# A change to a kernel

A Trainium2 kernel in raw Bass. Each change is traced through the code before it is run; then its result is given, and at the end why.

## The inputs

From the reference program:

~~~python
D_MODEL = 1024
BATCH = 1
SEQ = 256
DEPTH = 2
DEC_BATCH = 8
DEC_SEQ = 1
PAST_LEN = 1024
PAGE_SIZE = 128
PLE_DIM = 256
SSD_EXPAND = 2
SSD_D_INNER = SSD_EXPAND * D_MODEL
SSD_HEADDIM = 64
SSD_HEADS = SSD_D_INNER // SSD_HEADDIM
SSD_GROUPS = 4
SSD_HPG = SSD_HEADS // SSD_GROUPS
SSD_STATE = 128
SSD_CONV = 4
SSD_CHUNK = 128
SSD_CONV_DIM = SSD_D_INNER + 2 * SSD_GROUPS * SSD_STATE
SSD_IN_DIM = SSD_D_INNER + SSD_CONV_DIM + SSD_HEADS
NSA_HEADS = 16
NSA_KV_HEADS = 4
NSA_REP = NSA_HEADS // NSA_KV_HEADS
NSA_HEAD_DIM = D_MODEL // NSA_HEADS
NSA_BLOCK = 64
NSA_TOP_BLOCKS = 16
NSA_WINDOW = 512
NSA_QBLK = 16
NSA_KV_SLOTS = 4
NSA_IN_DIM = NSA_HEADS * NSA_HEAD_DIM + 6 * NSA_KV_HEADS * NSA_HEAD_DIM + 3 * NSA_HEADS
N_EXPERTS = 16
N_EXPERT_GROUPS = 4
EXPERTS_PER_GROUP = N_EXPERTS // N_EXPERT_GROUPS
MOE_TOP_K = 2
D_FF_EXPERT = 512
N_SSD_LAYERS = (DEPTH + 1) // 2
N_NSA_LAYERS = DEPTH // 2
DEEPNORM_ALPHA = (2.0 * DEPTH) ** 0.25
LN_EPS = 1e-5
~~~

The reference program's inputs, by name, type and shape:

~~~text
x_prompt: float32 [1, 256, 1024]
x_sample: float32 [8, 1, 1024]
state_ssm: float32 [1, 8, 32, 64, 128]
state_conv: float32 [1, 8, 3, 3072]
cache_kv: float32 [1, 80, 128, 4, 4, 64]
cache_win: float32 [1, 8, 512, 2, 4, 64]
page_table: int32 [8, 8]
p_prompt: float32 [2, 1, 256, 256]
p_sample: float32 [2, 8, 1, 256]
ssd_w_in: float32 [1, 1024, 5152]
ssd_conv_w: float32 [1, 4, 3072]
ssd_conv_b: float32 [1, 3072]
ssd_dt_bias: float32 [1, 32]
ssd_a_log: float32 [1, 32]
ssd_d: float32 [1, 32]
ssd_norm_g: float32 [1, 2048]
ssd_w_out: float32 [1, 2048, 1024]
nsa_w_in: float32 [1, 1024, 2608]
nsa_pos_w: float32 [1, 2, 64, 4]
nsa_w_out: float32 [1, 1024, 1024]
ln1_g: float32 [2, 1024]
ln1_b: float32 [2, 1024]
ln2_g: float32 [2, 1024]
ln2_b: float32 [2, 1024]
router_w: float32 [1024, 16]
router_bias: float32 [16]
moe_w_gate: float32 [2, 16, 1024, 512]
moe_w_up: float32 [2, 16, 1024, 512]
moe_w_down: float32 [2, 16, 512, 1024]
ple_proj: float32 [2, 256, 1024]
ple_gate: float32 [2, 1024, 1024]
~~~

## The kernel

This version passes the check below. Parts that the changes do not touch are left out, as marked.

~~~python
from contextlib import ExitStack
import numpy as np
import concourse.bass as bass
from concourse import mybir
F32 = mybir.dt.float32
I32 = mybir.dt.int32
ALU = mybir.AluOpType
ACT = mybir.ActivationFunctionType
AX = mybir.AxisListType
P = 128
D = 1024
KD = D // P
SEQ = 256
DB = 8
T = SEQ + DB
QT = SEQ // P
DI, HD, NH, NG, NS, NCONV = 2048, 64, 32, 4, 128, 4
CD = DI + 2 * NG * NS
JX = DI // P
JC = CD // P
AH, AKV, REP, BLK, WIN, PAST, PAGE = 16, 4, 4, 64, 512, 1024, 128
NPG = PAST // PAGE
NBP = PAST // BLK
# ... lines 24 to 26 left out
CH = 4096
# ... lines 28 to 30 left out
class Chain:
    def __init__(self, sem):
        self.sem, self.n = sem, 0
    def __call__(self, eng, ins):
        self.n += 1
        ins.then_inc(self.sem, 1)
        eng.wait_ge(self.sem, self.n)
def trunk(nc, I, O):
    root = ExitStack()
    with root:
        def sem(name):
            return root.enter_context(nc.semaphore(name))
# ... lines 43 to 46 left out
        ident = keep("ident", [P, P])
# ... lines 48 to 55 left out
        wb = keep("pos_softmax", [P, 4, BLK])
        wst = keep("pos_stat", [P, 4])
        kcd = keep("cmp_dec", [P, 4, DB, NBP])
        ptab = keep("page_table", [1, DB * NPG], I32)
        iotaT, tokid = keep("token_numbers", [P, T]), keep("token_ids", [P, 3])
        dve_step, act_step, pool_step = (Chain(sem(n)) for n in ("dve_step", "act_step", "pool_step"))
        ld_const, ld_u = sem("ld_const"), [sem(f"ld_unit{n}") for n in range(8)]
        ld_chunk = [sem("ld_chunk0"), sem("ld_chunk1")]
        chunk_count = [0, 0]
        stored = sem("stored")
        n_stored = [0]
        chunk = [ring[:, 1, c * CH:(c + 1) * CH] for c in range(3)]
        def load_chunk(sp, c, src):
            sp.dma_start(chunk[c][:, 0:src.shape[1]], src).then_inc(ld_chunk[c], 16)
        def store(eng, dst, src):
            n_stored[0] += 16
            eng.dma_start(dst, src).then_inc(stored, 16)
        proj_done, proj_taken = sem("proj_done"), sem("proj_taken")
        x_rows = [nc.dram_tensor(f"x_rows{L}", [T, D], F32, kind="Internal").ap() for L in range(2)]
        def load_unit(sp, L, n, dst):
# ... lines 76 to 82 stand in the diff
            return sp.value_load(ptab[0:1, i:i + 1], min_val=0, max_val=I["cmp_pages"].shape[0] - 1)
        def load_cmp(sp, b):
# ... lines 85 to 90 stand in the diff
        router_sems = [sem("r_" + n) for n in ("log", "sig", "turn", "gate", "rank", "slots", "xtr", "xtok", "idx", "tok", "rows", "got", "over", "row0", "row1")]
        ple_sems = [sem("e_" + n) for n in ("ld", "done", "sig", "out", "proj", "pre")]
        moe_sems = [sem("m_" + n) for n in ("gather", "packed", "gate_up", "silu", "hid", "turned", "ht", "down", "ys", "scatter", "acc")]
        over_sems = [[sem(f"over{L}_{n}") for n in ("ld", "dve", "pe", "act")] for L in range(2)]
# ... lines 95 to 98 left out
        with ExitStack() as ssd:
# ... lines 100 to 108 left out
            with ExitStack() as st:
# ... lines 110 to 118 left out
                NT = JC + 1
                taken = lambda m: 2 * (m + 1)
                nchunk = (NT + 3) // 4
                with nc.Block() as block:
                    @block.sync
                    def _(sp):
                        sp.dma_start(xT[:], I["xT"].rearrange("(k p) t -> p k t", p=P)).then_inc(ld_x, 16)
                        for c in range(nchunk):
# ... lines 127 to 129 left out
                            if c == 0:
                                for dst, name in ((convp[:], "conv_params"), (taps[:, :, 0:3, :], "conv_state"),
# ... lines 132 to 135 left out
                                    sp.dma_start(dst, I[name]).then_inc(ld_const, 16)
                                sp.dma_start(wb[:], I["pos_w"]).then_inc(ld_pos, 16)
                                sp.dma_start(ptab[:], I["page_table"]).then_inc(ld_pos, 16)
# ... lines 139 to 145 left out
                    def _(pe):
                        pe.wait_ge(ld_x, 16)
                        for m in range(NT):
# ... lines 149 to 153 left out
                            M = P if m < NT - 1 else NH
                            wc = chunk[s][:, 0:KD * (512 if m < NT - 1 else NH)].rearrange("p (k n) -> p k n", k=KD)
# ... lines 156 to 209 left out
            with ExitStack() as st:
# ... lines 211 to 246 left out
                with nc.Block() as block:
# ... lines 248 to 316 left out
                    def _(pe):
                        tr = nc.tensor.transpose
# ... lines 319 to 501 left out
            with ExitStack() as st:
# ... lines 503 to 505 left out
                o_done, o_taken, d0, t0 = proj_done, proj_taken, JC + 1, 2 * JC + 1
                base = [c * 16 for c in chunk_count]
                with nc.Block() as block:
# ... lines 509 to 524 left out
                    def _(pe):
# ... lines 526 to 531 left out
                        for m in range(KD):
# ... lines 533 to 537 left out
                            wc = chunk[c % 2].rearrange("p (k n) -> p k n", k=JX)
# ... lines 539 to 597 left out
        CAP = 64
        def tail(L, out=None):
            ld_p, e_done, e_sig, e_out, e_proj, e_pre = ple_sems
# ... lines 601 to 605 left out
            with ExitStack() as st:
# ... lines 607 to 655 left out
                with nc.Block() as block:
                    @block.sync
                    def _(sp):
                        sp.dma_start(pT, I["pT"][L].rearrange("(k p) t -> p k t", p=P)).then_inc(ld_p, 16)
                        sp.dma_start(wple, I["ple_proj"][L].rearrange("p (k n) -> p k n", k=2)).then_inc(ld_p, 16)
# ... lines 661 to 672 left out
                        def over_load(e):
                            sp.wait_ge(o_dve, NDV * e + 1)
                            for w, name in enumerate(("moe_w_gate", "moe_w_up", "moe_w_down")):
                                src = I[name][bass.ds(NE * L + e, 1)].rearrange("a p n -> (a p) n")
# ... lines 677 to 679 left out
                        sp.wait_ge(down_done, n1 + NP2)
                        overflow(sp, over_load)
                        if L == 0:
                            load_cmp(sp, 0)
# ... lines 684 to 692 stand in the diff
                                store(sp, out[:, m:m + 2, :], xT[:, m:m + 2, :])
                    @block.tensor
                    def _(pe):
                        tr, mm = nc.tensor.transpose, nc.tensor.matmul
# ... lines 697 to 776 left out
                        def turn(i):
                            pe.wait_ge(hid_ok, n1 + i + 1)
                            if i >= 1:
                                pe.wait_ge(acc_ok, n8 + 8 * (i - 1) + 5)
                            for f in range(NF):
                                last = tr(ob[0][:, f * P:(f + 1) * P], hid[:, f * P:(f + 1) * P], ident[:])
                            last.then_inc(turned, 1)
# ... lines 784 to 839 left out
                        for m in range(KD):
# ... lines 841 to 845 left out
                            wc = unit(n).rearrange("p (k n) -> p k n", k=KD)
# ... lines 847 to 852 left out
                    def _(act):
                        A_ = nc.scalar.activation
# ... lines 855 to 919 left out
                    def _(dve):
# ... lines 921 to 933 left out
                        i1 = V.tensor_tensor(e4, si, sj, ALU.is_equal)
# ... lines 935 to 960 left out
                        for q0, q1, n in ((0, 2, P), (2, 3, DB)):
                            pk = hb[0][0:n, q0 * NE:q1 * NE].rearrange("p (q e) -> p q e", e=NE)
                            i1 = V.tensor_tensor(slot[0:n, q0:q1, :], pk, insel[0:n, q0:q1, :], ALU.mult)
# ... lines 964 to 969 left out
                        def slot_gates(i, n, bank):
                            V.tensor_copy(idxi[:, i:i + n], bank[:, 0:17 * n].rearrange("p (i c) -> p i c", c=17)[:, :, 0]).then_inc(r_tok, 1)
                            V.tensor_copy(idxf[:, i:i + n], bank[:, 0:17 * n].rearrange("p (i c) -> p i c", c=17)[:, :, 0])
                            for h in range(2):
                                r, c = slice(64 * h, 64 * h + 64), 1 + 2 * i + h
                                src = bank[r, c:c + 1] if n == 1 else bank[r, 3:3 + 19 * n].rearrange("p (i c) -> p i c", c=19)[:, :, h]
                                i1 = V.tensor_copy(gcol[r, i:i + n], src)
                            dve_step(dve, i1)
                        onehot(0, 2)
                        for q0, q1, n in ((0, 2, P), (2, 3, DB)):
                            pk = hb[0][0:n, q0 * NE:q1 * NE].rearrange("p (q e) -> p q e", e=NE)
                            i1 = V.tensor_scalar(gover[0:n, q0:q1, :], pk, CAP + 0.5, None, ALU.is_gt)
# ... lines 982 to 992 left out
                        def add(i):
                            for d in range(KD):
# ... lines 995 to 997 left out
                                V.tensor_tensor(acc[:, d, :], acc[:, d, :], sc_bank[d % 4][:, 0:T], ALU.add).then_inc(acc_ok, 1)
                        for i in range(NP2):
# ... lines 1000 to 1006 left out
                            else:
                                dve.wait_ge(r_idx, 2 * L + 2)
                                slot_gates(1, NP2 - 1, ob[1])
                                for j in range(NP2):
                                    i1 = scatter_gates(j)
                                i1.then_inc(r_tok, 1)
# ... lines 1013 to 1015 left out
                        def over_add(e):
                            dve.wait_ge(o_dve, NDV * e + 1)
                            V.tensor_scalar(gox, gto[:], ident[0:NE, bass.ds(e, 1)], None, ALU.mult).then_inc(o_dve, 1)
# ... lines 1019 to 1023 left out
                            for d in range(KD):
                                dve.wait_ge(o_pe, NPE * e + NF + d + 2)
                                V.tensor_tensor(acc[:, d, :], acc[:, d, :], ob[0][:, 0:T], ALU.add).then_inc(o_dve, 1)
                        dve.wait_ge(acc_ok, n8 + 8 * NP2)
                        overflow(dve, over_add, zero_row, lambda: dve.wait_ge(o_dve, 1 + NDV * NE))
                        V.memset(cmax[:], 0.0).then_inc(r_over, 1)
                        ln_b.dve(dve)
                        for m in range(KD):
# ... lines 1032 to 1037 stand in the diff
                return nsa.enter_context(nc.sbuf_tensor(name, shape, dt))
            qT = sb("q_T", [P, KD, T])
            kvT = sb("kv_T", [P, KVT, T])
            oT = sb("o_T", [P, KD, T])
# ... lines 1042 to 1052 left out
            pc = sb("cmp_probs", [P, QT, AH, 4])
            pst = sb("cmp_stat", [P, QT, AH])
            pct = sb("cmp_probs_T", [4 * AH, SEQ])
# ... lines 1056 to 1063 left out
            ss, sw = sb("s_sel", [P, PAST + 1]), sb("s_win", [P, WIN + 1])
            sc, pcn, nb, tmp = sb("s_cmp", [P, NBP]), sb("p_cmp", [P, NBP]), sb("block_bias", [P, NBP]), sb("imp_tmp", [P, NBP])
            nmx, sums, rcp, ex_ = sb("d_negmax", [P, 3]), sb("d_sum", [P, 3]), sb("d_rcp", [P, 3]), sb("excluded", [P, 2])
            pnd = sb("p_new_diag", [P, 2, DB])
            ptd = sb("d_probs_T", [P, 12, P])
            k18 = sb("d_small_keys", [P, 2, DB, 2 + NBP])
            pcd, pnt = sb("d_pcmp_T", [NBP, P]), sb("d_pnew_T", [DB, 2, P])
            ctmp = ss[:, 0:4 * SEQ].rearrange("p (a t) -> p a t", a=4)
            qbd = chunk[2][:, 0:2 * DB * 144].rearrange("p (a c) -> p a c", a=2)
            od = chunk[2][:, 2 * DB * 144:2 * DB * 144 + 512]
# ... lines 1074 to 1088 stand in the diff
                sem("u_" + n) for n in ("score", "soft", "exp", "wgt", "scaled", "tr", "pts", "pv", "ot"))
            k18_ok, gl_ok, s_small, s_half, imp_in, imp_ok, imp_read, win_read, to_exp, exped, p_ok, t_ok, t_taken, o_head, o_turned = (
                sem("d_" + n) for n in ("k18", "gl", "s_small", "s_half", "imp_in", "imp", "imp_read", "win_read", "to_exp", "exped", "p", "t", "tk",
                                        "o_head", "o_turned"))
# ... lines 1093 to 1096 left out
            def load_kv(sp, j):
                s = KV_SLOT[j]
                for g in range(4):
                    if j < 4:
                        b, table, first = 2 * g + j % 2, "ksel_pages", 4 * (j // 2)
                    elif j < 6:
                        sp.dma_start(kv_buf[s][:, g * 1024:(g + 1) * 1024].rearrange("p (c t) -> p c t", c=2), I["kwin"][2 * g + j - 4]).then_inc(ld_kv[s], 16)
                        continue
                    elif (j - 6) % 3 == 2:
                        sp.dma_start(kv_buf[s][:, g * 1024:(g + 1) * 1024].rearrange("p (a c) -> p a c", a=4), I["vwin"][2 * g + (j - 6) // 3]).then_inc(ld_kv[s], 16)
                        continue
                    else:
                        b, table, first = 2 * g + (j - 6) // 3, "vsel_pages", 4 * ((j - 6) % 3)
                    pages = [page_number(sp, b * NPG + first + q) for q in range(4)]
                    for q in range(4):
                        src = I[table][bass.ds(pages[q], 1)].rearrange("a p c -> (a p) c")
                        sp.dma_start(kv_buf[s][:, (4 * g + q) * 256:(4 * g + q + 1) * 256], src).then_inc(ld_kv[s], 16)
# ... lines 1114 to 1119 stand in the diff
                    for b in range(3, DB):
                        sp.wait_ge(c_used, b - 2)
                        load_cmp(sp, b)
                    for j in range(3):
                        sp.wait_ge(c_used, 6 + j)
                        load_kv(sp, j)
                    sp.wait_ge(tile_done, d0 + 20)
                    load_kv(sp, 3)
                    sp.wait_ge(tile_done, d0 + 21)
# ... lines 1129 to 1149 stand in the diff
                        nc.gpsimd.tensor_scalar(s[:, 0:P], s[:, 0:P], wgt[:, u % 6, 0:1], None, ALU.mult).then_inc(scaled, 1)
                        nc.gpsimd.tensor_scalar(s[:, P:3 * P], s[:, P:3 * P], wgt[:, u % 6, 1:2], None, ALU.mult).then_inc(scaled, 1)
                @block.tensor
                def _(pe):
                    tr, mm = nc.tensor.transpose, nc.tensor.matmul
                    for m in range(NT):
                        c, s = m // 4, (m // 4) % 2
                        if m % 4 == 0:
                            pe.wait_ge(ld_chunk[s], n_base[s] + 16 * (c // 2 + 1))
                        if m >= 8:
                            pe.wait_ge(tile_taken, t0 + m - 7)
                        M = P if m < NT - 1 else 3 * AH
                        wc = chunk[s][:, 0:KD * (512 if m < NT - 1 else M)].rearrange("p (k n) -> p k n", k=KD)
# ... lines 1163 to 1165 left out
                    def score(pair):
                        i, kt = pair // 2, (K_WIN if pair % 2 else K_SEL) + pair // 8
                        if pair:
                            pe.wait_ge(soft_done, 4 * pair)
# ... lines 1170 to 1175 left out
                    def turn(u):
                        pe.wait_ge(scaled, 2 * u + 2)
                        if u >= 2:
                            pe.wait_ge(pts_ok, u - 1)
                        elif u == 0:
                            pe.wait_ge(vtok_ok, 2)
                        for a in range(3):
                            last = tr(pt[2 + u % 2][:, a * P:(a + 1) * P], sbuf[:, u % 6, a * P:(a + 1) * P], ident[:])
                        last.then_inc(tr_ok, 1)
                    def values(pair):
                        i, v = pair // 2, pair % 2
                        ob = pt[4 + i % 2]
                        if v == 0:
                            if i == 0:
                                pe.wait_ge(pct_ok, 3)
                            if i >= 2:
                                pe.wait_ge(ot_ok, i - 1)
                            mm(ob[:, 0:SEQ], vci[:, i, :], pct[:], start=True, stop=False, skip_group_check=True)
                        pe.wait_ge(pts_ok, 2 * pair + 2)
# ... lines 1195 to 1198 left out
                            vw = slice(v * 256 + (2 * (i // 4) + half) * 64, v * 256 + (2 * (i // 4) + half) * 64 + 64)
                            mm(ob[64 * half:64 * half + 64, P:SEQ], vtok[:, 1, vw], pts[:, half, SEQ:3 * P], start=False, stop=v == 1,
                               skip_group_check=True).then_inc(pv_ok, 1)
                    def dec_keys(j):
# ... lines 1203 to 1209 stand in the diff
                            for g in range(4):
                                q0 = (2 * g + t) * P + 32 * g
                                last = mm(dp[a][32 * g:32 * g + 32, :], qbd[:, p, q0:q0 + 32], k5[:, g, :, p, :], start=t == 0 and p == 0, stop=t == 1 and p == 1)
                        last.then_inc(kv_used, 1)
                    def dec_small():
                        pe.wait_ge(s_half, 1)
                        pe.wait_ge(k18_ok, 1)
                        for t in range(2):
                            for p in range(2):
                                for g in range(4):
                                    q0 = (2 * g + t) * P + 32 * g
                                    mm(dp[0][32 * g:32 * g + 32, 0:2 + NBP], qbd[:, p, q0:q0 + 32], k18[:, p, 2 * g + t, :], start=t == 0 and p == 0, stop=t == 1 and p == 1)
                        pe.wait_ge(gl_ok, 1)
                        mm(dp[0][:, 18:21], gl[:].rearrange("k b h -> k (b h)"), gsel[:], start=True, stop=True).then_inc(s_small, 1)
                    def dec_importance():
                        pe.wait_ge(imp_in, 1)
                        mm(dp[0][:, 32:32 + NBP], g4[:], pcn[:], start=True, stop=True).then_inc(imp_ok, 1)
                    def dec_window(j):
                        t, s = j - 4, KV_SLOT[j]
                        if j == 4:
                            pe.wait_ge(s_half, 2)
                        pe.wait_ge(ld_kv[s], kv_landed(j))
                        k4 = kv_buf[s].rearrange("p (g c t) -> p g c t", g=4, c=2)
                        for p in range(2):
                            for g in range(4):
                                q0 = (2 * g + t) * P + 32 * g
                                last = mm(dp[1][32 * g:32 * g + 32, :], qbd[:, p, q0:q0 + 32], k4[:, g, p, :], start=t == 0 and p == 0, stop=t == 1 and p == 1)
                        last.then_inc(kv_used, 1)
                    def turn_cmp_values(n):
                        if n == 0:
                            pe.wait_ge(imp_read, 1)
                        elif n == 1:
                            pe.wait_ge(win_read, 1)
                        else:
                            pe.wait_ge(t_taken, n - 1)
                        for b in range(2):
                            for p in range(2):
                                last = tr(dp[n % 2][0:NBP, (2 * b + p) * P:(2 * b + p + 1) * P], kcd[:, 2 + p, 2 * n + b, :], ident[:])
# ... lines 1248 to 1255 stand in the diff
                    def turn_small():
                        pe.wait_ge(t_taken, 6)
                        tr(dp[1][0:NBP, 0:P], sc[:], ident[:])
                        tr(dp[1][0:DB, P:2 * P], pnd[:, 0, :], ident[:])
                        tr(dp[1][0:DB, 2 * P:3 * P], pnd[:, 1, :], ident[:]).then_inc(t_ok, 1)
                    def dec_values(j):
                        t, r, s = (j - 6) // 3, (j - 6) % 3, KV_SLOT[j]
                        o = [dp[0][32 * g:32 * g + 32, t * 256:(t + 1) * 256] for g in range(4)]
                        if j == 6:
                            pe.wait_ge(t_taken, 8)
# ... lines 1266 to 1276 left out
                        last.then_inc(kv_used, 1)
# ... lines 1278 to 1305 left out
                    for i in range(KD):
                        if i == 4:
                            pe.wait_ge(vnew_ok, 1)
                        last = tr((pt[5], dp[1])[i // 4][0:64, (i % 4) * P:(i % 4 + 1) * P], vx[:, i * 64:(i + 1) * 64], ident[:])
                    last.then_inc(pre_tr, 1)
                    for pair in range(NU // 2):
                        if pair + 2 < NU // 2:
# ... lines 1313 to 1340 stand in the diff
                        if pair >= 1:
                            values(pair - 1)
                        if 12 <= pair <= 14:
                            dec_values(2 * pair - 17)
                        turn(2 * pair + 1)
# ... lines 1346 to 1348 left out
                def _(act):
                    A_ = nc.scalar.activation
                    for m in range(NT):
                        act.wait_ge(tile_done, d0 + m + 1)
                        if m < KD:
                            A_(qT[:, m, :], pb[m % 8][:, 0:T], ACT.Copy, scale=QS).then_inc(tile_taken, 1)
                        elif m < NT - 1:
                            A_(kvT[:, m - KD, :], pb[m % 8][:, 0:T], ACT.Copy).then_inc(tile_taken, 1)
                        else:
                            A_(gT_[:], pb[m % 8][0:3 * AH, 0:T], ACT.Sigmoid).then_inc(tile_taken, 1)
                        c = (m + 1) // 4 + 1
                        if (m + 1) % 4 == 0 and 2 <= c < nchunk:
                            load_chunk(act, c % 2, I["nsa_w_in"][c] if c < nchunk - 1 else I["nsa_w_gates"])
                    def exps(u):
                        act.wait_ge(soft_done, 2 * u + 2)
                        if u >= 6:
                            act.wait_ge(wgt_ok, u - 5)
# ... lines 1366 to 1381 stand in the diff
                        act.wait_ge(pre_tr, q + 1)
                        A_(vtok[:, q, :], pt[2 + q][:], ACT.Copy).then_inc(vtok_ok, 1)
                    act.wait_ge(cexp_in, 1)
                    A_(pc[:], pc[:], ACT.Exp).then_inc(cexp, 1)
                    exps(2)
                    exps(3)
# ... lines 1388 to 1408 stand in the diff
                @block.vector
# ... lines 1410 to 1427 stand in the diff
                    for p in range(2):
                        for half in range(2):
                            r = slice(64 * half, 64 * half + 64)
                            i1 = V.tensor_copy(qbd[r, p, :].rearrange("q (b c) -> q b c", c=144)[:, :, 8 * p + 4 * half:8 * p + 4 * half + 4],
                                               qT[r, 4 * p:4 * p + 4, SEQ:T].rearrange("q r b -> q b r"))
                    i1.then_inc(q_ok, 1)
                    dve.wait_ge(tile_taken, t0 + KD + 4)
                    for a in range(4):
                        i1 = V.tensor_tensor(ctmp[:, a, :].rearrange("p (n l) -> p n l", l=BLK), kvT[:, a, 0:SEQ].rearrange("p (n l) -> p n l", l=BLK),
                                             wb[:, a:a + 1, :].to_broadcast([P, 4, BLK]), ALU.mult)
                    dve_step(dve, i1)
                    V.tensor_reduce(kc[:].rearrange("p a n -> p (a n)"), ctmp[:].rearrange("p a (n l) -> p (a n) l", l=BLK), AX.X, ALU.add).then_inc(kc_ok, 1)
                    dve.wait_ge(kc_ok, 1)
                    for p in range(2):
                        for half in range(2):
                            r, base = slice(64 * half, 64 * half + 64), 288 * p + 16 * half
                            V.tensor_copy(kcx[r, p, half, :], kc[r, p, :])
                            i1 = V.tensor_copy(vx[r, base:base + 272].rearrange("q (r c) -> q r c", c=68)[:, :, 0:4],
                                               kc[r, 2 + p:3 + p, :].to_broadcast([64, 4, 4]))
                    i1.then_inc(kc_ok, 1)
                    compress(DB - 1)
                    dve.wait_ge(ld_nc, 16 * 11)
                    def soft(u):
# ... lines 1451 to 1456 left out
                        V.tensor_reduce(nm[:, u % 6, 0:1], s[:, 0:P], AX.X, ALU.max, negate=True).then_inc(soft_done, 1)
                        V.tensor_reduce(nm[:, u % 6, 1:2], s[:, P:3 * P], AX.X, ALU.max, negate=True).then_inc(soft_done, 1)
# ... lines 1459 to 1468 left out
                    def take_half(a):
                        dve.wait_ge(kv_used, 2 * a + 2)
                        V.tensor_tensor(ss[:, a * 512:(a + 1) * 512], dp[a][:], biasd[:, a * 512:(a + 1) * 512], ALU.add).then_inc(s_half, 1)
                    def cmp_scores():
# ... lines 1473 to 1477 left out
                        V.tensor_reduce(nmx[:, 0:1], sc[:], AX.X, ALU.max, negate=True).then_inc(to_exp, 1)
                    def cmp_probs():
                        dve.wait_ge(exped, 1)
                        dve_step(dve, V.reciprocal(rcp[:, 0:1], sums[:, 0:1]))
                        V.tensor_scalar(pcn[:], sc[:], rcp[:, 0:1], None, ALU.mult).then_inc(imp_in, 1)
                        dve.wait_ge(imp_in, 1)
                        V.tensor_scalar(sc[:], pcn[:], gd[:, 0:1], None, ALU.mult).then_inc(p_ok, 1)
                    def exclude():
                        dve.wait_ge(imp_ok, 1)
                        V.tensor_copy(tmp[:], dp[0][:, 32:32 + NBP]).then_inc(imp_read, 1)
                        dve.wait_ge(imp_read, 1)
                        dve_step(dve, V.tensor_reduce(ex_[:, 0:1], tmp[:, 1:NBP], AX.X, ALU.min))
                        dve_step(dve, V.tensor_scalar(nb[:], tmp[:], ex_[:, 0:1], None, ALU.is_equal))
                        dve_step(dve, V.tensor_tensor(nb[:], nb[:], idx[:], ALU.mult))
                        dve_step(dve, V.tensor_reduce(ex_[:, 1:2], nb[:, 1:NBP], AX.X, ALU.max))
                        dve_step(dve, V.tensor_scalar(nb[:], idx[:], ex_[:, 1:2], NEG, ALU.is_equal, ALU.mult))
                        s3 = ss[:, 0:PAST].rearrange("p (n l) -> p n l", l=BLK)
                        dve_step(dve, V.tensor_tensor(s3, s3, nb[:].unsqueeze(2).to_broadcast([P, NBP, BLK]), ALU.add))
                        V.tensor_reduce(nmx[:, 1:2], ss[:], AX.X, ALU.max, negate=True).then_inc(to_exp, 1)
                    def window_scores():
                        dve.wait_ge(kv_used, 6)
# ... lines 1499 to 1507 stand in the diff
                        V.tensor_scalar(pnd[:, v - 1, :], mb[:], x[:, x.shape[1] - 1:x.shape[1]], None, ALU.mult).then_inc(p_ok, 1)
                    soft(0)
                    soft(1)
                    dve.wait_ge(pre_tr, 3)
                    V.tensor_copy(gtok[:], dp[0][:, 0:96].rearrange("p (q c) -> p q c", q=QT)).then_inc(gtok_ok, 1)
                    dve.wait_ge(pre_tr, 4)
                    V.tensor_copy(vnew[:], dp[1][0:DB, :]).then_inc(vnew_ok, 1)
# ... lines 1515 to 1522 left out
                    V.tensor_tensor(f(pc), f(pc), bc, ALU.subtract).then_inc(cexp_in, 1)
# ... lines 1524 to 1530 left out
                    dve.wait_ge(gtok_ok, 1)
                    dve_step(dve, V.tensor_tensor(pst[:], pst[:], g3[:, :, :, 0], ALU.mult))
                    V.tensor_tensor(f(pc), f(pc), bc, ALU.mult).then_inc(pc_ok, 1)
# ... lines 1534 to 1536 left out
                    V.tensor_copy(vci[:, 0:4, :], pt[5][0:64, :].rearrange("p (i m) -> p i m", i=4)).then_inc(pct_ok, 1)
                    V.tensor_copy(vci[:, 4:8, :], dp[1][0:64, :].rearrange("p (i m) -> p i m", i=4)).then_inc(pct_ok, 1)
                    for u in range(NU):
                        if u + 4 < NU:
# ... lines 1541 to 1547 stand in the diff
                            for p in range(2):
                                V.tensor_copy(k18[:, p, :, 0:1], kvT[:, K_SEL + p, SEQ:T].unsqueeze(2))
                                V.tensor_copy(k18[:, p, :, 1:2], kvT[:, K_WIN + p, SEQ:T].unsqueeze(2))
                                i1 = V.tensor_copy(k18[:, p, :, 2:2 + NBP], kcd[:, p, :, :])
# ... lines 1552 to 1569 stand in the diff
                            V.tensor_copy(pnt[:], dp[1][0:DB, P:3 * P].rearrange("p (a c) -> p a c", a=2)).then_inc(t_taken, 1)
                        if u >= 7 and (u - 7) % 4 == 0:
                            out_tile((u - 7) // 4)
                    out_tile(KD - 1)
                    dve.wait_ge(o_turned, 1)
                    for p in range(2):
                        for half in range(2):
                            for t in range(2):
                                r, h0 = slice(64 * half, 64 * half + 64), 8 * p + 4 * half
                                V.tensor_copy(oT[r, 4 * p:4 * p + 4, SEQ:T].rearrange("q r (g t) -> q t g r", t=2)[:, t],
                                              dp[1][r, (2 * t + p) * P:(2 * t + p + 1) * P].rearrange("q (g x h) -> q x g h", x=2, h=AH)[:, t, :, h0:h0 + 4])
            chunk_count[0] += (nchunk + 1) // 2
# ... lines 1582 to 1597 stand in the diff
                @block.vector
                def _(dve):
                    for m in range(KD):
                        dve.wait_ge(o_done, d0 + m + 1)
# ... lines 1602 to 1610 stand in the diff
            def _(sp):
                sp.wait_ge(stored, n_stored[0])
def consts():
    c = {}
    r = np.arange(P)
    c["ident"] = np.eye(P, dtype=np.float32)
# ... lines 1617 to 1644 left out
def kernel(x_prompt, x_sample, state_ssm, state_conv, cache_kv, cache_win, page_table, p_prompt, p_sample,
# ... lines 1646 to 1694 left out
    I = {n: nc.dram_tensor("in_" + n, a.shape, mybir.dt.from_np(a.dtype), kind="ExternalInput").ap() for n, a in ins.items()}
# ... lines 1696 to 1709 left out
~~~

## The check

Each version is built for the chip and then run in the instruction-level simulator with its race detector on. The run must end, and the outputs must be finite and agree with the reference within bounds. A version can fail by a data race, a semaphore race, a deadlock, NaN or inf, wrong values, a read of memory that it has not written, or a refusal by the build. The simulator fills memory that was never written with NaN and refuses most reads of bytes that still belong to an earlier tile.

## Change 1, to the kernel above

~~~diff
--- before.py
+++ after.py
@@ -76,7 +76,7 @@
             i, r = n // 6, n % 6
             src = I[("moe_w_gate", "moe_w_up", "moe_w_down")[r // 2]][NE * L + 2 * i + r % 2] if i < NE // 2 else I["ple_gate"][2 * L + r]
             sp.dma_start(dst, src).then_inc(ld_u[n % 8], 16)
-        ld_cmp = [sem(f"ld_cmp{n}") for n in range(3)]
+        ld_cmp, c_used = [sem(f"ld_cmp{n}") for n in range(3)], sem("c_used")
         cmp_slot = lambda b: (b + 2) % 3
         cmp_buffer = lambda b: ring[:, 0, cmp_slot(b) * CH:(cmp_slot(b) + 1) * CH].rearrange("p (n c t) -> p n c t", n=NPG, c=4)
         def page_number(sp, i):
@@ -85,6 +85,12 @@
             pages = [page_number(sp, b * NPG + n) for n in range(NPG)]
             for n in range(NPG):
                 sp.dma_start(cmp_buffer(b)[:, n], I["cmp_pages"][bass.ds(pages[n], 1)].rearrange("a p c t -> (a p) c t")).then_inc(ld_cmp[cmp_slot(b)], 16)
+        def cmp_multiply(eng, b, a):
+            x = cmp_buffer(b)[:, :, a, :].rearrange("p n (c l) -> p n c l", l=BLK)
+            return eng.tensor_tensor(x, x, wb[:, a:a + 1, :].unsqueeze(1).to_broadcast([P, NPG, 2, BLK]), ALU.mult)
+        def cmp_sum(eng, b, a):
+            x = cmp_buffer(b)[:, :, a, :].rearrange("p n (c l) -> p n c l", l=BLK)
+            return eng.tensor_reduce(kcd[:, a, b, :].rearrange("p (n c) -> p n c", c=2), x, AX.X, ALU.add)
         def unit_value(L, n):
             return 16 * (L * (7 if n % 8 < 2 else 6) + n // 8 + 1)
         ln_sems = [sem("ln_" + n) for n in ("mean", "cent", "sq", "var", "sqrt", "norm", "out")]
@@ -684,9 +690,8 @@
                             sp.wait_ge(ln_sems[0], 2 * L + 2)
                             for c in range(2):
                                 load_chunk(sp, c, I["nsa_w_in"][c])
-                            for c in range(2):
-                                sp.wait_ge(e_done, 4 * c + 4)
-                                load_cmp(sp, 1 + c)
+                            sp.wait_ge(e_done, 4)
+                            load_cmp(sp, 1)
                         if out is not None:
                             for m in range(0, KD, 2):
                                 sp.wait_ge(e_out, KD * L + m + 2)
@@ -1032,6 +1037,16 @@
                             dve.wait_ge(e_sig, KD * L + m + 1)
                             dve_step(dve, V.tensor_tensor(sgm[:, m % 2, :], sgm[:, m % 2, :], ple[:, m, :], ALU.mult))
                             V.tensor_tensor(xT[:, m, :], sgm[:, m % 2, :], acc[:, m, :], ALU.add).then_inc(e_out, 1)
+                            if L == 0 and m < 4:
+                                if m == 0:
+                                    dve.wait_ge(ld_cmp[cmp_slot(0)], 16 * NPG)
+                                i1 = cmp_multiply(V, 0, m)
+                                if m == 3:
+                                    dve_step(dve, i1)
+                            elif L == 0:
+                                i1 = cmp_sum(V, 0, m - 4)
+                                if m == 7:
+                                    i1.then_inc(c_used, 1)
         tail(0)
         with ExitStack() as nsa:
             def sb(name, shape, dt=F32):
@@ -1074,15 +1089,16 @@
             pb = [nsa.enter_context(nc.psum_tensor(f"na{i}", [P, 512], F32)) for i in range(8)]
             pt, dp = pb[0:6], pb[6:8]
             kv_buf = [ring[:, 0, n * CH:(n + 1) * CH] for n in range(3)] + chunk[0:2]
-            KV_SLOT = (1, 2, 0, 3, 4, 1, 2, 0, 3, 1, 2, 0)
+            KV_SLOT = (1, 2, 0, 3, 4, 1, 2, 0, 3, 4, 1, 2)
             kv_dmas = lambda j: 4 if j in (4, 5, 8, 11) else 16
             kv_landed = lambda j: sum(16 * kv_dmas(m) for m in range(j + 1) if KV_SLOT[m] == KV_SLOT[j])
             tile_done, tile_taken, d0, t0 = proj_done, proj_taken, JC + 1 + KD, 2 * JC + 1 + KD
             NT = KD + KVT + 1
             nchunk = (NT + 3) // 4
             n_base = [16 * c for c in chunk_count]
-            c_used = sem("c_used")
+            c_mult = sem("c_mult")
             ld_kv, kv_used, q_zero, q_ok, ld_nc = [sem(f"d_ldkv{n}") for n in range(5)], sem("d_kv_used"), sem("d_q_zero"), sem("d_q_ok"), sem("n_ld")
+            ld_wo = [sem("n_ld_wo0"), sem("n_ld_wo1")]
             kc_ok, pre_tr, vtok_ok, gtok_ok, vnew_ok, csc, cexp_in, cexp, pc_ok, pc_tr, pct_ok = (
                 sem("h_" + n) for n in ("kc", "pre_tr", "vtok", "gtok", "vnew", "csc", "cexp_in", "cexp", "pc", "pc_tr", "pct"))
             score_done, soft_done, ex_done, wgt_ok, scaled, tr_ok, pts_ok, pv_ok, ot_ok = (
@@ -1114,6 +1130,7 @@
             with nc.Block() as block:
                 @block.sync
                 def _(sp):
+                    load_cmp(sp, 2)
                     for dst, n in ((dm, "dist_masked"), (cbias, "cmp_bias"), (cmask, "cmp_mask"), (biasd, "bias_dec"), (biasw, "bias_win"), (cbd, "bias_cmp"),
                                    (g4, "same_group"), (idx, "block_idx"), (mb, "batch_mask"), (gmask, "gate_mask"), (gsel, "gate_sel")):
                         sp.dma_start(dst[:], I[n]).then_inc(ld_nc, 16)
@@ -1129,21 +1146,23 @@
                     load_kv(sp, 4)
                     sp.wait_ge(tile_taken, t0 + NT)
                     store(sp, O["kv"], kvT[:])
-                    for j in range(5, 9):
+                    for j in range(5, 12):
                         sp.wait_ge(kv_used, j - 4)
                         load_kv(sp, j)
-                    for j in range(9, 12):
-                        sp.wait_ge(kv_used, j - 3)
-                        load_kv(sp, j)
-                    load_chunk(sp, 1, I["nsa_w_out"][1])
+                    sp.wait_ge(kv_used, 8)
+                    sp.dma_start(kv_buf[0], I["nsa_w_out"][0]).then_inc(ld_wo[0], 16)
                     sp.wait_ge(kv_used, 9)
-                    load_chunk(sp, 0, I["nsa_w_out"][0])
-                    for n in (1, 2, 0):
-                        sp.wait_ge(kv_used, 12 if n == 0 else 9 + n)
+                    sp.dma_start(kv_buf[3], I["nsa_w_out"][1]).then_inc(ld_wo[1], 16)
+                    for n in (1, 2):
+                        sp.wait_ge(kv_used, 10 + n)
                         load_unit(sp, 1, n, kv_buf[n])
                 @block.gpsimd
                 def _(pool):
                     nc.gpsimd.memset(qbd, 0.0).then_inc(q_zero, 1)
+                    for b in range(1, DB):
+                        pool.wait_ge(ld_cmp[cmp_slot(b)], 16 * NPG * (b // 3 + 1))
+                        for a in range(2, 4):
+                            cmp_multiply(nc.gpsimd, b, a).then_inc(c_mult, 1)
                     for u in range(NU):
                         pool.wait_ge(wgt_ok, u + 1)
                         s = sbuf[:, u % 6, :]
@@ -1203,7 +1222,9 @@
                         t, a, s = j % 2, j // 2, KV_SLOT[j]
                         if j == 0:
                             pe.wait_ge(q_ok, 1)
-                            pe.wait_ge(pct_ok, 2)
+                            pe.wait_ge(gtok_ok, 1)
+                        if j == 1:
+                            pe.wait_ge(pct_ok, 3)
                         pe.wait_ge(ld_kv[s], kv_landed(j))
                         k5 = kv_buf[s].rearrange("p (g q c t) -> p g q c t", g=4, q=4, c=2)
                         for p in range(2):
@@ -1248,8 +1269,8 @@
                         last.then_inc(t_ok, 1)
                     def turn_probs(n):
                         pe.wait_ge(t_taken, n + 3)
-                        pe.wait_ge(p_ok, 2 if n < 2 else 3)
-                        x = ss[:, n * 512:(n + 1) * 512] if n < 2 else sw[:, 0:WIN]
+                        pe.wait_ge(p_ok, 2 if n == 0 else 3)
+                        x = ss[:, (n - 1) * 512:n * 512] if n else sw[:, 0:WIN]
                         for a in range(4):
                             last = tr(dp[n % 2][:, a * P:(a + 1) * P], x[:, a * P:(a + 1) * P], ident[:])
                         last.then_inc(t_ok, 1)
@@ -1313,28 +1334,30 @@
                             score(pair + 2)
                         if pair == 0:
                             pe.wait_ge(pc_ok, 1)
-                            pe.wait_ge(gtok_ok, 1)
+                            pe.wait_ge(pct_ok, 2)
                             for q in range(QT):
-                                last = tr(dp[0][0:64, q * P:(q + 1) * P], pc[:, q].rearrange("p h n -> p (h n)"), ident[:])
+                                last = tr(dp[1][0:64, q * P:(q + 1) * P], pc[:, q].rearrange("p h n -> p (h n)"), ident[:])
                             last.then_inc(pc_tr, 1)
-                        if 1 <= pair <= 4:
-                            dec_keys(pair - 1)
-                        if 5 <= pair <= 6:
-                            dec_window(pair - 1)
-                        if pair == 7:
+                        if pair <= 3:
+                            dec_keys(pair)
+                        if pair == 5:
+                            dec_window(4)
+                        if pair == 6:
                             dec_importance()
-                        if 9 <= pair <= 10:
-                            turn_cmp_values(2 * pair - 18)
+                        if 8 <= pair <= 9:
+                            turn_cmp_values(2 * pair - 16)
+                        if 10 <= pair <= 11:
+                            turn_probs(2 * pair - 20)
+                        turn(2 * pair)
+                        if pair == 3:
+                            dec_small()
+                        if pair == 5:
+                            dec_window(5)
+                        if 8 <= pair <= 9:
+                            turn_cmp_values(2 * pair - 15)
+                        if pair == 10:
+                            turn_probs(1)
                         if pair == 11:
-                            turn_probs(0)
-                            turn_probs(1)
-                        turn(2 * pair)
-                        if pair == 4:
-                            dec_small()
-                        if 9 <= pair <= 10:
-                            turn_cmp_values(2 * pair - 17)
-                        if pair == 11:
-                            turn_probs(2)
                             turn_small()
                         if 12 <= pair <= 14:
                             dec_values(2 * pair - 18)
@@ -1366,16 +1389,15 @@
                         s = sbuf[:, u % 6, :]
                         A_(s[:, 0:P], s[:, 0:P], ACT.Exp, bias=nm[:, u % 6, 0:1], accum_out=sm[:, u % 6, 0:1]).then_inc(ex_done, 1)
                         A_(s[:, P:3 * P], s[:, P:3 * P], ACT.Exp, bias=nm[:, u % 6, 1:2], accum_out=sm[:, u % 6, 1:2]).then_inc(ex_done, 1)
-                    def dec_exp(n):
-                        act.wait_ge(to_exp, n + 1)
-                        x = (sc, ss, sw)[n]
+                    def dec_exp(x, n, ready):
+                        act.wait_ge(to_exp, ready)
                         A_(x[:], x[:], ACT.Exp, bias=nmx[:, n:n + 1], accum_out=sums[:, n:n + 1]).then_inc(exped, 1)
                     def take_cmp_values(n):
                         act.wait_ge(t_ok, n + 1)
                         A_(vcd[:, 2 * n:2 * n + 2, :].rearrange("p b d -> p (b d)"), dp[n % 2][0:NBP, :], ACT.Copy).then_inc(t_taken, 1)
                     def take_probs(n):
                         act.wait_ge(t_ok, n + 5)
-                        A_(ptd[:, 4 * n:4 * n + 4, :].rearrange("p a c -> p (a c)"), dp[n % 2][:], ACT.Copy).then_inc(t_taken, 1)
+                        A_(ptd[:, 4 * (n + 2) % 12:4 * (n + 2) % 12 + 4, :].rearrange("p a c -> p (a c)"), dp[n % 2][:], ACT.Copy).then_inc(t_taken, 1)
                     exps(0)
                     exps(1)
                     for q in range(QT):
@@ -1388,21 +1410,20 @@
                     for u in range(NU):
                         if u + 4 < NU:
                             exps(u + 4)
-                        if u == 11:
-                            dec_exp(0)
-                        if u in (17, 18):
-                            dec_exp(u - 16)
-                        if u == 22:
-                            take_probs(0)
-                            take_probs(1)
+                        if u == 9:
+                            dec_exp(sc, 0, 1)
+                        if u == 13:
+                            dec_exp(sw, 2, 2)
+                        if u == 15:
+                            dec_exp(ss, 1, 3)
                         act.wait_ge(tr_ok, u + 1)
                         if u >= 2:
                             act.wait_ge(pv_ok, u - 1)
                         A_(pts[:, u % 2, :], pt[2 + u % 2][:, 0:3 * P], ACT.Copy).then_inc(pts_ok, 1)
-                        if 18 <= u <= 21:
-                            take_cmp_values(u - 18)
-                        if u == 22:
-                            take_probs(2)
+                        if 16 <= u <= 19:
+                            take_cmp_values(u - 16)
+                        if 20 <= u <= 22:
+                            take_probs(u - 20)
                         if u == 30:
                             act.wait_ge(kv_used, 12)
                             A_(od, dp[0][:], ACT.Copy).then_inc(o_head, 1)
@@ -1410,18 +1431,18 @@
                 def _(dve):
                     V = nc.vector
                     def compress(b):
-                        x4 = [cmp_buffer(b)[:, :, a, :].rearrange("p n (c l) -> p n c l", l=BLK) for a in range(4)]
                         dve.wait_ge(ld_cmp[cmp_slot(b)], 16 * NPG * (b // 3 + 1))
-                        for a in range(4):
-                            i1 = V.tensor_tensor(x4[a], x4[a], wb[:, a:a + 1, :].unsqueeze(1).to_broadcast([P, NPG, 2, BLK]), ALU.mult)
-                        dve_step(dve, i1)
-                        for a in range(4):
-                            i1 = V.tensor_reduce(kcd[:, a, b, :].rearrange("p (n c) -> p n c", c=2), x4[a], AX.X, ALU.add)
-                        i1.then_inc(c_used, 1)
+                        cmp_multiply(V, b, 0)
+                        dve_step(dve, cmp_multiply(V, b, 1))
+                        cmp_sum(V, b, 0)
+                        cmp_sum(V, b, 1)
+                        dve.wait_ge(c_mult, 2 * b)
+                        cmp_sum(V, b, 2)
+                        cmp_sum(V, b, 3).then_inc(c_used, 1)
                     V.memset(kcx[:], 0.0)
                     i1 = V.memset(vx[:], 0.0)
                     dve_step(dve, i1)
-                    for b in range(DB - 1):
+                    for b in range(1, DB - 1):
                         compress(b)
                     dve.wait_ge(q_zero, 1)
                     dve.wait_ge(tile_taken, t0 + KD)
@@ -1499,9 +1520,8 @@
                         V.tensor_tensor(sw[:, 0:WIN], dp[1][:], biasw[:], ALU.add).then_inc(win_read, 1)
                         dve.wait_ge(win_read, 1)
                         V.tensor_reduce(nmx[:, 2:3], sw[:], AX.X, ALU.max, negate=True).then_inc(to_exp, 1)
-                    def dec_probs(v):
-                        x = (None, ss, sw)[v]
-                        dve.wait_ge(exped, 1 + v)
+                    def dec_probs(x, v, ready):
+                        dve.wait_ge(exped, ready)
                         dve_step(dve, V.reciprocal(rcp[:, v:v + 1], sums[:, v:v + 1]))
                         dve_step(dve, V.tensor_tensor(rcp[:, v:v + 1], rcp[:, v:v + 1], gd[:, v:v + 1], ALU.mult))
                         dve_step(dve, V.tensor_scalar(x[:], x[:], rcp[:, v:v + 1], None, ALU.mult))
@@ -1541,7 +1561,7 @@
                             soft(u + 4)
                         if u == 0:
                             dve.wait_ge(pc_tr, 1)
-                            V.tensor_copy(pct[:], dp[0][0:64, 0:SEQ]).then_inc(pct_ok, 1)
+                            V.tensor_copy(pct[:], dp[1][0:64, 0:SEQ]).then_inc(pct_ok, 1)
                         if u + 2 < NU:
                             scale(u + 2)
                         if u == 1:
@@ -1552,18 +1572,20 @@
                             i1.then_inc(k18_ok, 1)
                         if u == 2:
                             V.tensor_tensor(gl[:], gT_[:, SEQ:T].unsqueeze(2).to_broadcast([48, DB, AH]), gmask[:].unsqueeze(1).to_broadcast([48, DB, AH]), ALU.mult).then_inc(gl_ok, 1)
-                        if u in (6, 10):
-                            take_half((u - 6) // 4)
-                        if u == 10:
+                        if u in (4, 8):
+                            take_half(u // 4 - 1)
+                        if u == 8:
                             cmp_scores()
-                        if u == 13:
+                        if u == 11:
                             cmp_probs()
-                        if u == 15:
+                        if u == 12:
                             window_scores()
+                        if u == 14:
+                            exclude()
                         if u == 16:
-                            exclude()
-                        if u in (20, 21):
-                            dec_probs(u - 19)
+                            dec_probs(sw, 2, 2)
+                        if u == 18:
+                            dec_probs(ss, 1, 3)
                         if u == 24:
                             dve.wait_ge(t_ok, 8)
                             V.tensor_copy(pcd[:], dp[1][0:NBP, 0:P])
@@ -1582,16 +1604,15 @@
             chunk_count[1] += nchunk // 2
             o_done, o_taken = proj_done, proj_taken
             d0, t0 = (n + JC + 2 * KD + KVT + 2 for n in (0, JC))
-            base = [16 * c for c in chunk_count]
             with nc.Block() as block:
                 @block.tensor
                 def _(pe):
                     for m in range(KD):
                         if m % 4 == 0:
-                            pe.wait_ge(ld_chunk[m // 4], base[m // 4] + 16)
+                            pe.wait_ge(ld_wo[m // 4], 16)
                         if m >= 4:
                             pe.wait_ge(o_taken, t0 + m - 3)
-                        wc = chunk[m // 4].rearrange("p (k n) -> p k n", k=KD)
+                        wc = kv_buf[3 * (m // 4)].rearrange("p (k n) -> p k n", k=KD)
                         for k in range(KD):
                             last = nc.tensor.matmul(pb[m % 4][:, 0:T], wc[:, k, (m % 4) * P:(m % 4 + 1) * P], oT[:, k, :], start=k == 0, stop=k == KD - 1)
                         last.then_inc(o_done, 1)
@@ -1602,9 +1623,9 @@
                         nc.vector.scalar_tensor_tensor(xT[:, m, :], xT[:, m, :], ALPHA, pb[m % 4][:, 0:T], ALU.mult, ALU.add).then_inc(o_taken, 1)
                 @block.sync
                 def _(sp):
+                    sp.wait_ge(o_done, d0 + 4)
+                    load_unit(sp, 1, 0, kv_buf[0])
                     sp.wait_ge(stored, n_stored[0])
-            for c in range(2):
-                chunk_count[c] += 1
         tail(1, out=O["y"])
         with nc.Block() as block:
             @block.sync
~~~

### Trace

1. Hunks in order.
 - Root: `c_used` moves up beside `ld_cmp`; `cmp_multiply` and `cmp_sum` are new, over `cmp_buffer(b)`, `wb`, `kcd`.
 - Tail SP: with L == 0, only batches 0 and 1 are loaded.
 - Tail DVE: batch 0 is multiplied at m 0..3 and summed at m 4..7.
 - NSA setup: new `KV_SLOT`, `c_mult`, `ld_wo`.
 - NSA SP: batch 2 load first; kv loads 5..11 under one rule; output weights go to `kv_buf[0]` and `kv_buf[3]`; units 1 and 2 follow.
 - Pool: planes 2 and 3 of batches 1..7.
 - PE: `dec_keys` waits; `turn_probs` order; prompt probabilities turned in `dp[1]`; new pair schedule.
 - ACT: `dec_exp` order and times, `take_probs` destination.
 - DVE: split `compress`, new times.
 - Projection: `ld_wo`, `kv_buf[3 * (m // 4)]`, unit 0 loaded here; `chunk_count` increments dropped.

2. Compress slots. `cmp_slot` gives 2,0,1,2,0,1,2,0 for b = 0..7. In the tail, batch 1 (slot 0) still follows `e_done` 4. Batch 2 (slot 1), formerly after `e_done` 8, is now issued in the NSA block, after the tail block. Batch 3 reuses slot 2 under `c_used >= 1`, which is batch 0's `i1.then_inc(c_used, 1)` at m == 7. Batch b leaves `c_used` at b+1, so `b - 2` still names batch b-3. First kv loads: 6 is batch 5 (slot 1), 7 is batch 6 (slot 2), 8 is batch 7 (slot 0), matching `KV_SLOT` 1,2,0.

3. Can the tail's DVE wait hang? It needs `ld_cmp[2] >= 128`. SP issues `load_cmp(sp, 0)` before waiting on `ln_sems` or `e_done`, so no cycle arises there. The four multiplies finish before the sums by `dve_step` at m == 3, the last of them. The Trainium skill warns that same-engine read-after-write on VectorE needs a semaphore; this is one. `wb` is loaded in the first block; its softmax lines are left out. The old NSA vector block used `wb` right after two memsets, so the softmax precedes that block; exactly where is not printed.

4. Pool against DVE. Pool waits for `ld_cmp`: b=1 128, b=2 128, b=3 256, b=5 256, b=7 384; these are full counts of each slot. It increments `c_mult` twice per batch, so after batch b it is 2b, the DVE wait. DVE multiplies planes 0 and 1, Pool 2 and 3: disjoint bytes. Could the next load overwrite Pool's planes? SP waits on `c_used`, incremented after `c_mult`, so Pool's accesses are ordered too. Operands are SBUF fp32, legal for GpSimd. The memset of `qbd` precedes this and depends on nothing, and Pool's batch work needs only SP and DVE progress; no cycle.

5. KV slots 1,2,0,3,4,1,2,0,3,4,1,2. Load j waits `kv_used >= j - 4`, i.e. use of item j-5. j=5 reuses slot 1 of j=0; j=8 slot 3 of j=3; j=9 slot 4 of j=4; j=11 slot 2 of j=6. All match. `kv_landed(9)` = 64 + 256 = 320 and `kv_landed(5)` = 256 + 64; the per-slot totals agree. PE uses items 0..11 in order.
 Weights: `kv_used` 8 frees j=7 (slot 0), 9 frees j=8 (slot 3), 11 frees j=10 (slot 1), 12 frees j=11 (slot 2). Correct.

6. Projection. `ld_wo` is at 16 only after its single DMA. m 0..3 read `kv_buf[0]`, m 4..7 `kv_buf[3]`, each 4096 = 8·512 columns. Unit 0 overwrites slot 0 after `o_done >= d0 + 4`, four tiles done. d0 = JC+2KD+KVT+2 equals the NSA d0 plus NT. No `ld_chunk` increments occur for these loads, consistent with the dropped counts.

7. `dp` at pair 0. PE waits `pc_ok` 1 and `pct_ok` 2; the second is the copy of `vci[:, 4:8]` out of `dp[1]`, so transposes into `dp[1]` follow its last reader. `dec_keys(0)` writes `dp[0]` after `gtok_ok`. Might hidden compressed-score reads of `dp[0]` remain? Any at this point would feed `pc`, and `pc_ok` is already waited. `dec_keys(2)` writes `dp[1]` after `pct_ok` 3, waited at j == 1. DVE reaches `pct_ok` 3 after `soft(4)`, whose scores PE issues at the top of pair 0, and `pc_tr`, incremented before `dec_keys(0)`. Closed.

8. Middle of the schedule. `take_half(0)` at u=4 needs `kv_used` 2 (pair 1). `dec_small` at pair 3 needs `s_half` 1 (u=4), `k18_ok`, `gl_ok` (u=1, 2). `take_half(1)` at u=8 needs `kv_used` 4 (pair 3). `dec_window(4)` at pair 5 needs `s_half` 2; `score(7)` just before already waits `soft_done` 28, reached at u=9.
 `dec_importance` at pair 6 needs `imp_in` from u=11. That needs `exped` 1 from ACT u=9, where `exps(13)` comes first; ACT u=8 needs `pv_ok` 7, given by `values(3)` in pair 4. `soft(15)` needs `score(7)` in pair 5. So pair 6 may wait safely. Its write to `dp[0]` follows `cmp_scores`.

9. Exponential order. `to_exp` runs 1 compressed, 2 window (u=12), 3 selected (u=14). ACT takes sc at u=9, sw at 13, ss at 15. `window_scores` needs `kv_used` 6 (pair 5), `exclude` needs `imp_ok` (pair 6). `dec_probs(sw, 2, 2)` at u=16 and `(ss, 1, 3)` at u=18 match `exped`. `dec_probs(ss)` cannot hold up ACT u=15, whose `to_exp` wait is for u=14 and whose `exps(19)` needs `soft(19)` from u=15. The maxima sit in separate `nmx` columns.

10. Late `dp` rounds. Pairs 8 and 9 turn compressed values 0..3; n=0 waits `imp_read`, n=1 `win_read`, n=2 `t_taken` 1, n=3 `t_taken` 2. ACT takes them at u=16..19; u=17 needs `turn(17)` and `pv_ok` 16, both in pair 8, before n=3 in pair 9.
 `turn_probs(0)` at pair 10 needs `t_taken` 3 from ACT u=18, with `turn(18)` and `values(8)` in pair 9. `turn_probs(1)` needs 4 from u=19. `turn_probs(2)` needs 5 from u=20, whose `pv_ok` 19 comes in pair 10. `turn_small` needs 6 from u=21. ACT u=22 takes the last with `turn(22)` and `values(10)` in pair 11, and the latter does not wait for it.

11. `p_ok` and layout. n=0 reads `sw` at `p_ok` 2, n=1 and 2 read halves of `ss` at 3. `4 * (n + 2) % 12` gives 8, 0, 4: window in rows 8..11, selected halves in 0..7, the same places as before. `pnd` columns are still v-1.
 `t_taken` has two producers. Can 8 be met early? ACT supplies seven, DVE one, and `dec_values(6)` waits for all eight; the DVE increment needs `t_ok` 8, after every smaller wait. Closed.

12. Ranking: no fault found. The riskiest new access is Pool's in-place multiply in ring slots reused by DMA, closed by `dve.wait_ge(c_mult, 2 * b)` ahead of the `c_used` increment. Residual doubt is in omitted lines, mainly where `wb` is completed. The forecast is a pass.

Verdict before the run: it passes the check (chance of passing: 87 in 100).

### Result

The version passed the check. It also gave the right result on a Trainium2 chip.

## Why change 1 passed

A near version failed with a semaphore race:

~~~text
SemaphoreRace: PE (I-9589) waits for semaphore $178 n_ld_wo >= 16, which can be met by SP (I-7780) (incremented it to 16) and also by SP (I-7782) (incremented it to 32): on hardware the wait may pass after either.
~~~

From that version to this one:

~~~diff
--- before.py
+++ after.py
@@ -1099,5 +1099,5 @@
             c_mult = sem("c_mult")
             ld_kv, kv_used, q_zero, q_ok, ld_nc = [sem(f"d_ldkv{n}") for n in range(5)], sem("d_kv_used"), sem("d_q_zero"), sem("d_q_ok"), sem("n_ld")
-            ld_wo = sem("n_ld_wo")
+            ld_wo = [sem("n_ld_wo0"), sem("n_ld_wo1")]
             kc_ok, pre_tr, vtok_ok, gtok_ok, vnew_ok, csc, cexp_in, cexp, pc_ok, pc_tr, pct_ok = (
                 sem("h_" + n) for n in ("kc", "pre_tr", "vtok", "gtok", "vnew", "csc", "cexp_in", "cexp", "pc", "pc_tr", "pct"))
@@ -1151,7 +1151,7 @@
                         load_kv(sp, j)
                     sp.wait_ge(kv_used, 8)
-                    sp.dma_start(kv_buf[0], I["nsa_w_out"][0]).then_inc(ld_wo, 16)
+                    sp.dma_start(kv_buf[0], I["nsa_w_out"][0]).then_inc(ld_wo[0], 16)
                     sp.wait_ge(kv_used, 9)
-                    sp.dma_start(kv_buf[3], I["nsa_w_out"][1]).then_inc(ld_wo, 16)
+                    sp.dma_start(kv_buf[3], I["nsa_w_out"][1]).then_inc(ld_wo[1], 16)
                     for n in (1, 2):
                         sp.wait_ge(kv_used, 10 + n)
@@ -1610,5 +1610,5 @@
                     for m in range(KD):
                         if m % 4 == 0:
-                            pe.wait_ge(ld_wo, 16 * (m // 4 + 1))
+                            pe.wait_ge(ld_wo[m // 4], 16)
                         if m >= 4:
                             pe.wait_ge(o_taken, t0 + m - 3)
~~~

The NSA block's SP queue already issued the two halves of the output weights; the change gives them new buffers, waits and semaphores, one into `kv_buf[0]` after `kv_used` 8 and one into `kv_buf[3]` after `kv_used` 9. Nothing makes SP wait for the first transfer before it issues the second, so both can be in flight together. The projection must know which half has landed. Here it does: each transfer has its own semaphore, and `pe.wait_ge(ld_wo[m // 4], 16)` can be met only by the single DMA that fills the buffer about to be read.

The near version put both on one `ld_wo`. Its first PE wait, for 16, could be met by either of the two SP DMAs, which is what the message says: I-7780 taking it to 16 and I-7782 to 32. The deciding rule is in the message, and the Trainium skill's DMA page gives the chip's side: engines finish independently, so the later DMA's early increments can fill the count while the earlier one's data is still landing, hence one semaphore per in-flight slot. The kernel before the change was protected by `load_chunk`, which increments `ld_chunk[c]`, a separate semaphore for each chunk.

The trace in hindsight. The forecast was right. Step 6 decided it with "`ld_wo` is at 16 only after its single DMA"; it did not say that a shared semaphore would fail, though that is the nearest fault. Recounting the slots in step 5 gives 320 for `kv_landed(9)` and 320 for `kv_landed(5)`, as written; the `c_mult` target 2b in step 4 and the `ptd` rows 8, 0, 4 in step 11 also hold. Step 3 rested on left-out lines for where `wb` is completed; the simulator pass settles that doubt for the simulator, and the chip run gave the right result. Step 7 argued about hidden readers of `dp[0]` only through `pc_ok`.

To carry over. When loads are moved to a new semaphore, check for each wait below the final count whether a second DMA in flight on that semaphore could supply the increments; if so, each destination needs its own, or the second DMA must be ordered after the wait or after the increments that the wait counts.
